# A change to a kernel

A Trainium2 kernel in Tile. Each change is traced through the code before it is run; then its result is given, and at the end why.

## The inputs

From the reference program:

~~~python
D_MODEL = 1024
BATCH = 1
SEQ = 256
DEPTH = 2
GRID_W = 64
CTX_LEN = 256
ATT_HEADS = 8
ATT_HEAD_DIM = 64
ATT_QK_DIM = ATT_HEADS * 2 * ATT_HEAD_DIM
ATT_V_DIM = ATT_HEADS * 2 * ATT_HEAD_DIM
Q_BLOCK = 128
ROPE_BASE = 10000.0
ROPE_PAIRS = ATT_HEAD_DIM // 4
SSD_D_INNER = 2 * D_MODEL
SSD_HEAD_DIM = 64
SSD_HEADS = SSD_D_INNER // SSD_HEAD_DIM
SSD_GROUPS = 8
SSD_STATE = 128
SSD_CONV = 5
SSD_CHUNK = 128
SSD_CONV_DIM = SSD_D_INNER + 2 * SSD_GROUPS * SSD_STATE
D_FF = 4 * D_MODEL
N_BRANCH = 2
N_MOD = 6
IN_DIM = 2 * ATT_QK_DIM + ATT_V_DIM + SSD_D_INNER + SSD_CONV_DIM + 2 * SSD_HEADS + N_BRANCH * D_MODEL
kernel_name = 'hybrid_diffattn_ssd_dit_trunk'
~~~

The reference program's inputs, by name, type and shape:

~~~text
x: float32 [1, 256, 1024]
c: float32 [1, 1024]
ctx: float32 [1, 256, 1024]
c_ctx: float32 [1024]
ada_w: float32 [2, 1024, 6144]
ada_b: float32 [2, 6144]
norm_mix_g: float32 [2, 1024]
w_in: float32 [2, 1024, 11328]
conv_w: float32 [2, 5, 4096]
conv_b: float32 [2, 4096]
dt_bias_f: float32 [2, 32]
dt_bias_b: float32 [2, 32]
a_log_f: float32 [2, 32]
a_log_b: float32 [2, 32]
ssd_d: float32 [2, 32]
ssd_norm_g: float32 [2, 2048]
lambda_q1: float32 [2, 64]
lambda_k1: float32 [2, 64]
lambda_q2: float32 [2, 64]
lambda_k2: float32 [2, 64]
attn_subln_g: float32 [2, 128]
w_attn_o: float32 [2, 1024, 1024]
w_ssd_o: float32 [2, 2048, 1024]
w_out: float32 [2, 1024, 1024]
norm_mlp_g: float32 [2, 1024]
w_mlp1: float32 [2, 1024, 4096]
w_mlp2: float32 [2, 4096, 1024]
final_norm_g: float32 [1024]
~~~

## The kernel

This version passes the check below. Parts that the changes do not touch are left out, as marked.

~~~python
import math
from contextlib import ExitStack, nullcontext
import numpy as np
import concourse.bass as bass
import concourse.tile as tile
from concourse import mybir
from concourse._compat import with_exitstack
F32 = mybir.dt.float32
F32R = mybir.dt.float32r
BF16 = mybir.dt.bfloat16
I32 = mybir.dt.int32
AF = mybir.ActivationFunctionType
ALU = mybir.AluOpType
AX = mybir.AxisListType
PSUM = bass.MemoryType.PSUM
DRAM = bass.MemoryType.DRAM
P = 128
D = 1024
KD = D // P
SEQ = 256
TOK = 512
NT = 4
DEPTH = 2
G = 8
HPG = 4
HD = 64
KF = 4
NV = 8 + 8 + 16 + 160 + 32 + 16 + 1 + 48
VB = 288
EARLY = (0, 1, 2, 8, "c", "x", 3, "x", 5, 9, 6, -1, 10, -2, 11, -3, 7, 4, -4, 12, -5, 13, -6, 14, -7, 15, -8)
POOLF = ((6, 0), (6, 1), (7, 0), (7, 1))
HDVE = ((6, 1), (7, 0), (7, 1))
LATER = (((6, 0), (9, 1), (10, 0), (10, 1), (-5, 0), (-5, 1)), ((6, 1), (11, 0), (11, 1), (4, 0)), ((7, 0), (4, 1), (12, 0), (-6, 0), (12, 1)),
         ((7, 1), (13, 0), (-7, 0), (13, 1), (-6, 1)), ((14, 0), (14, 1)), ((15, 0), (15, 1), (-7, 1)), (), ())
@with_exitstack
def trunk(ctx, tc, x_in, c_in, c_col, ada_w, wt, wb, pv, rows, consts, fin_g, out):
    nc = tc.nc
    V, A, PE, GP = nc.vector, nc.scalar, nc.tensor, nc.gpsimd
    pool = lambda name, bufs=1, **kw: ctx.enter_context(tc.tile_pool(name=name, bufs=bufs, **kw))
    cp = pool("cp")
    wp = pool("wp")
    hp = pool("hp")
    sp = pool("sp")
    dp = pool("dp", space=DRAM)
    pp = pool("pp", bufs=3, space=PSUM)
    pm = pool("pm", bufs=5, space=PSUM)
    onecol = cp.tile([P, 1], F32, name="onecol")
    V.memset(onecol, 1.0)
    cact_d = dp.tile([P, 2, D], F32, name="cact_d")
    modcs = []
    for l in range(DEPTH):
        modcs.append(cp.tile([P, 48, 2], F32, name=f"modc{l}"))
    def S_tile(i, n=TOK):
        return sp.tile([P, n], F32, tag=f"S{i}", name=f"S{i}")
    def raw_tile(src, n):
        raw = wp.tile([P, n], F32, tag="raw", name="raw", bufs=3)
        nc.sync.dma_start(raw, src)
        return raw
    def load_w(src, n=D, split=False):
        raw = raw_tile(src, n)
        hi = wp.tile([P, n], F32R, tag="whi", name="whi", bufs=3)
        A.copy(hi, raw)
        lo = wp.tile([P, n], F32R, tag="wlo", name="wlo", bufs=3)
        m = n // 2 if split else n
        GP.tensor_sub(lo[:, :m], raw[:, :m], hi[:, :m].bitcast(F32))
        if split:
            V.tensor_sub(lo[:, m:], raw[:, m:], hi[:, m:].bitcast(F32))
        return hi, lo
    def mm3(ps, w, xs, cols, first=True, last=True):
        hi, lo = w
        c = slice(*cols)
        nk = len(xs)
        for k, (xh, xl) in enumerate(xs):
            ks = slice(k * P, (k + 1) * P)
            PE.matmul(ps[:, c], lhsT=hi[:, ks], rhs=xh[:, c], start=first and k == 0, stop=False)
            PE.matmul(ps[:, c], lhsT=hi[:, ks], rhs=xl[:, c], start=False, stop=False)
            end = PE.matmul(ps[:, c], lhsT=lo[:, ks], rhs=xh[:, c], start=False, stop=last and k == nk - 1)
        return end
    def rsqrt_small(pl, y, x, shp):
        t = pl.tile(shp, F32, tag="nwt", name="nwt", bufs=2)
        V.tensor_scalar(t.bitcast(I32), x.bitcast(I32), 1, None, op0=ALU.logical_shift_right)
        V.tensor_scalar(y.bitcast(I32), t.bitcast(I32), -1.0, float(0x5F3759DF), op0=ALU.mult, op1=ALU.add)
        V.tensor_scalar(x, x, -0.5, None, op0=ALU.mult)
        for _ in range(3):
            V.tensor_mul(t, y, y)
            V.tensor_mul(t, t, x)
            V.scalar_tensor_tensor(out=y, in0=t, scalar=1.5, in1=y, op0=ALU.add, op1=ALU.mult)
    last_y = [None]
    def traced(engine):
        return next(i for i in reversed(nc.cur_bb.bb.instructions) if i.engine == engine)
    def behind(ins):
        return tc.issue_after(ins.ins) if ins is not None else nullcontext()
    def rstd_cols(pl, parts, T, scale, eps, table=False, mid=None, pin=None):
        nt = T // P
        pss = []
        for t in range(nt):
            pss.append(pm.tile([P, 1], F32, tag="m", name="ps_ss"))
        with behind(pin):
            for i, a in enumerate(parts):
                for t in range(nt):
                    PE.matmul(pss[t], lhsT=a[:, t * P:(t + 1) * P], rhs=onecol, start=i == 0, stop=i == len(parts) - 1)
        if mid:
            mid()
        m = pl.tile([P, nt], F32, tag="nm", name="nm", bufs=2)
        y = pl.tile([P, nt], F32, tag="ny", name="ny", bufs=2)
        for t in range(nt):
            V.tensor_scalar(m[:, t:t + 1], pss[t], scale, eps, op0=ALU.mult, op1=ALU.add)
        if table:
            r = pl.tile([P, nt], F32, tag="nr", name="nr", bufs=2)
            A.activation(r, m, AF.Sqrt)
            V.tensor_scalar(m, m, -0.5, None, op0=ALU.mult)
            V.reciprocal(y, r)
            V.tensor_mul(r, y, y)
            V.tensor_mul(r, r, m)
            last_y[0] = V.scalar_tensor_tensor(out=y, in0=r, scalar=1.5, in1=y, op0=ALU.add, op1=ALU.mult)
        else:
            rsqrt_small(pl, y, m, [P, nt])
        return y
    def rstd_rows(y, T, pin=None):
        pb = pm.tile([P, T], F32, tag="m", name="ps_bc")
        with behind(pin):
            for t in range(T // P):
                PE.matmul(pb[:, t * P:(t + 1) * P], lhsT=y[:, t:t + 1].to_broadcast([P, P]), rhs=ident,
                          start=True, stop=True)
        return pb
    def rstd_bc(pl, parts, T, scale, eps, table=False, mid=None):
        return rstd_rows(rstd_cols(pl, parts, T, scale, eps, table, mid), T)
    def sumsq(accs, src, T, f):
        if f == 0:
            A.activation(accs, src, AF.Square)
            return [accs]
        sq = t1.tile([P, T], F32, tag="ht", name="sq", bufs=3)
        A.activation(sq, src, AF.Square)
        if f == KD - 1:
            return [accs, sq]
        V.tensor_add(accs, accs, sq)
        return [accs]
    def ada(pl, ca, l, tiles, streams, split=(), load=None):
        for f in tiles:
            raw = (load or raw_tile)(ada_w[l, f], D)
            for s in streams:
                jt = "jka" if f in split else "jkv"
                junk = pl.tile([P, D], BF16, tag=jt, name=jt)
                if f in split:
                    pr = pl.tile([P, D], F32, tag="prod", name="prod", bufs=3)
                    GP.tensor_mul(pr, raw, ca[:, s, :])
                    A.activation(junk, pr, AF.Copy, scale=0.5, accum_out=modcs[l][:, f, s:s + 1])
                else:
                    V.tensor_tensor_reduce(out=junk, in0=raw, in1=ca[:, s, :], scale=0.5, scalar=0.0,
                                           op0=ALU.mult, op1=ALU.add, accum_out=modcs[l][:, f, s:s + 1])
    def ada_bias(l, f0, f1, ns):
        V.tensor_tensor(modcs[l][:, f0:f1, 0:ns], modcs[l][:, f0:f1, 0:ns],
                        pvs[l][:, 241 + f0:241 + f1].unsqueeze(2).to_broadcast([P, f1 - f0, ns]), op=ALU.add)
    def h_tiles():
        hs = []
        for k in range(KD):
            hi = hp.tile([P, TOK], F32R, tag=f"hh{k}", name=f"hh{k}")
            lo = hp.tile([P, TOK], F32R, tag=f"hl{k}", name=f"hl{k}")
            hs.append((hi, lo))
        return hs
    def norm_h(hs, xs, rb, sc, bi, s, k, dve=False):
        a, b = s * SEQ, s * SEQ + SEQ
        hi, lo = hs[k]
        t = t1.tile([P, SEQ], F32, tag="ht", name="ht", bufs=3)
        V.scalar_tensor_tensor(out=t, in0=xs[k][:, a:b], scalar=sc, in1=rb, op0=ALU.mult, op1=ALU.mult)
        if dve:
            A.activation(hi[:, a:b], t, AF.Identity, bias=bi)
            V.scalar_tensor_tensor(out=lo[:, a:b], in0=t, scalar=bi, in1=hi[:, a:b].bitcast(F32), op0=ALU.add, op1=ALU.subtract)
        else:
            A.activation(t, t, AF.Identity, bias=bi)
            A.copy(hi[:, a:b], t)
            GP.tensor_sub(lo[:, a:b], t, hi[:, a:b].bitcast(F32))
    def make_h(pl, hs, xs, rb, aff, bof, s, k):
        norm_h(hs, xs, rb, aff[:, k, s:s + 1], bof[:, k, s:s + 1], s, k)
    def affine(l, f0, g0, ns):
        a = npool.tile([P, KD, 2], F32, tag=f"aff{f0}{l}", name=f"aff{f0}{l}")
        V.scalar_tensor_tensor(out=a[:, :, 0:ns], in0=modcs[l][:, f0:f0 + 8, 0:ns], scalar=1.0,
                               in1=pvs[l][:, g0:g0 + 8].unsqueeze(2).to_broadcast([P, KD, ns]), op0=ALU.add, op1=ALU.mult)
        return a
    npool = ctx.enter_context(tc.tile_pool(name="np", bufs=1))
    cst = cp.tile([P, 8 * P + 544], F32, name="cst")
# ... lines 182 to 187 left out
    for l in range(DEPTH):
        pvs.append(cp.tile([P, NV], F32, name=f"pv{l}"))
    fing = cp.tile([P, KD], F32, name="fing")
    def load_consts():
        nc.sync.dma_start(cst[:, P:], consts[:, P:])
        nc.sync.dma_start(pvs[1], pv[1])
        nc.sync.dma_start(fing, fin_g)
    def v_mm(psv, toks, k, hi, lo, r, n):
        xh, xl = hs[k]
        for t in toks:
            ts_ = slice(t * P, (t + 1) * P)
            ps = psv[t]
            PE.matmul(ps[:, :n], lhsT=xh[:, ts_], rhs=hi[:, r], start=k == 0, stop=False)
            PE.matmul(ps[:, :n], lhsT=xl[:, ts_], rhs=hi[:, r], start=False, stop=False)
            end = PE.matmul(ps[:, :n], lhsT=xh[:, ts_], rhs=lo[:, r], start=False, stop=k == KD - 1)
        return end
    def v_ps(t):
        return pm.tile([P, TOK], F32, tag="m", name="ps_v")
    t1 = ctx.enter_context(tc.tile_pool(name="t1", bufs=1))
    first = len(nc.cur_bb.bb.instructions)
    with tc.tile_pool(name="t0", bufs=1) as t0:
        cact = t0.tile([P, 2, D], F32, name="cact")
        orow = t0.tile([1, P], F32, name="orow")
        V.memset(orow, 1.0)
        crs = []
        for s in range(2):
            cr = t0.tile([1, D], F32, name=f"cr{s}")
            nc.sync.dma_start(cr, c_in[s:s + 1, :])
            crs.append(cr)
        ccol = t0.tile([P, KD, 2], F32, name="ccol")
        nc.sync.dma_start(ccol, c_col)
        aws, wvs = {}, {}
        def early(f):
            aws[f] = t0.tile([P, D], F32, tag="eraw", name="eraw", bufs=10)
            nc.sync.dma_start(aws[f], ada_w[0, f])
        def early_w(k):
            wvs[k] = t0.tile([P, 512], F32, tag="wraw", name="wraw", bufs=6)
            nc.sync.dma_start(wvs[k], wb[0, :, k * 512:(k + 1) * 512])
        xs = []
        for i in EARLY:
            if i == "x":
                for k in range(len(xs), len(xs) + 4):
                    t = S_tile(k)
                    nc.sync.dma_start(t, x_in[:, k, :])
                    xs.append(t)
            elif i == "c":
                nc.sync.dma_start(ident, consts[:, 0:P])
# ... lines 235 to 239 left out
        ro = t0.tile([1, P], F32R, name="ro")
        A.copy(ro, orow)
        cth = t0.tile([P, KD, 2], F32, name="cth")
        warm = t0.tile([P, 1], F32, name="warm")
        pcs = []
        for s in range(2):
            for h in range(2):
                hs_ = slice(h * 512, h * 512 + 512)
                ch = t0.tile([1, 512], F32R, tag="ch", name="ch", bufs=2)
                A.copy(ch, crs[s][:, hs_])
                cl = t0.tile([1, 512], F32R, tag="cl", name="cl", bufs=2)
                V.tensor_sub(cl, crs[s][:, hs_], ch.bitcast(F32))
                pc = pm.tile([P, 512], F32, tag="m", name="ps_c")
# ... lines 253 to 259 left out
        def cact_bc(i):
            s, hs_, pc = pcs[i]
            ct = t0.tile([P, 512], F32, tag="ct", name="ct", bufs=2)
            A.activation(ct, pc, AF.Tanh, scale=0.5)
            V.scalar_tensor_tensor(out=cact[:, s, hs_], in0=ct, scalar=1.0, in1=pc, op0=ALU.add, op1=ALU.mult)
        am, prods = {}, {}
        def am_tile(f):
            if f not in am:
                am[f] = t0.tile([P, 2], F32, name=f"am{f}")
            return am[f]
        def ttr(f, s):
            junk = t0.tile([P, D], BF16, tag="jkv", name="jkv")
            V.tensor_tensor_reduce(out=junk, in0=aws[f], in1=cact[:, s, :], scale=0.5, scalar=0.0,
                                   op0=ALU.mult, op1=ALU.add, accum_out=am_tile(f)[:, s:s + 1])
        def prod(f, s):
            prods[f, s] = t0.tile([P, D], F32, tag="prod", name="prod", bufs=3)
            GP.tensor_mul(prods[f, s], aws[f], cact[:, s, :])
        def pacc(f, s):
            junk = t0.tile([P, D], BF16, tag="jka", name="jka")
            A.activation(junk, prods[f, s], AF.Copy, scale=0.5, accum_out=am_tile(f)[:, s:s + 1])
        def fix(f):
            m = am[f]
            if f < KD:
                V.tensor_scalar(m, m, ab0[:, f:f + 1], None, op0=ALU.add)
            else:
                V.tensor_scalar(m, m, ng0[:, f - KD:f - KD + 1], gb[:, f - KD:f - KD + 1], op0=ALU.mult, op1=ALU.add)
        pa = pp.tile([2, 512], F32, tag="pp", name="ps_ad")
        def shifts(q0, q1):
            for q in range(q0, q1):
                PE.matmul(pa, lhsT=ccol[:, q, :], rhs=aws[q // 2][:, (q % 2) * 512:(q % 2) * 512 + 512],
                          start=q == 0, stop=q == KD - 1)
        acc = t0.tile([P, TOK], F32, name="acc0")
        def square(k):
            if k == 0:
                A.activation(acc, xs[0], AF.Square)
            else:
                sq = t0.tile([P, TOK], F32, tag="sq", name="sq", bufs=3)
                A.activation(sq, xs[k], AF.Square)
                V.tensor_add(acc, acc, sq)
# ... lines 299 to 311 left out
        gb = t0.tile([P, KD], F32, name="gb")
        V.scalar_tensor_tensor(out=gb, in0=ab0[:, 8:16], scalar=1.0, in1=ng0, op0=ALU.add, op1=ALU.mult)
# ... lines 314 to 316 left out
        sh = t0.tile([2, 512], F32, name="sh")
        A.copy(sh, pa)
        pt = pp.tile([P, 4, 2], F32, tag="pp", name="ps_at")
        def shift_cols():
            for f in range(4):
                PE.transpose(pt[:, f, :], sh[:, f * P:(f + 1) * P], ident[0:2, 0:2])
        rb = rstd_bc(t0, [acc], TOK, 1.0 / D, 1e-6, table=True, mid=shift_cols)
        am03 = t0.tile([P, 4, 2], F32, name="am03")
        V.tensor_tensor(am03, pt, ab0[:, 0:4].unsqueeze(2).to_broadcast([P, 4, 2]), op=ALU.add)
        for f in range(4):
            am[f] = am03[:, f, :]
        rbs2 = [rb[:, 0:SEQ], rb[:, SEQ:TOK]]
        ttr(9, 0)
        hs = h_tiles()
        v0 = [v_ps(t) for t in range(NT)]
        for k in range(KD):
            hi = wp.tile([P, 512], F32R, tag="whi", name="whi", bufs=3)
            A.copy(hi, wvs[k])
            lo = wp.tile([P, 512], F32R, tag="wlo", name="wlo", bufs=3)
            GP.tensor_sub(lo, wvs[k], hi.bitcast(F32))
            for s in range(2):
                norm_h(hs, xs, rbs2[s], am[8 + k][:, s:s + 1], am[k][:, s:s + 1], s, k, dve=(k, s) in HDVE)
            v_mm(v0, range(NT), k, hi, lo, slice(0, 512), 512)
            for f, s in LATER[k]:
                if f < 0:
                    pacc(-f, s)
                elif (f, s) in POOLF:
                    prod(f, s)
                else:
                    ttr(f, s)
                if s == 1 and (f < 0 or (f, s) not in POOLF):
                    fix(abs(f))
        startup = nc.cur_bb.bb.instructions[first:]
        load_consts()
        nc.sync.dma_start(cact_d, cact)
    prev = {}
    for i in startup:
        if i.engine in prev:
            tc.add_manual_dep(i, prev[i.engine], mybir.DependencyInfo(mybir.DependencyClass.NoSync, mybir.DependencyReason.DATA),
# ... lines 356 to 359 left out
    for l in range(DEPTH):
        full = l < DEPTH - 1
        T = TOK if full else SEQ
        ntq = T // P
        chunks = (2, 3, 0, 1) if full else (0, 1)
        lam_init = 0.8 - 0.6 * math.exp(-0.3 * l)
        widx = [0]
        def next_w(split=False):
            i = widx[0]
            widx[0] += 1
            return load_w(wt[l, i], split=split)
        lay = ExitStack()
        lp = lay.enter_context(tc.tile_pool(name=f"lp{l}", bufs=1))
        pvl = pvs[l]
        nmg, nlg, sng = pvl[:, 0:8], pvl[:, 8:16], pvl[:, 16:32]
        cw, cb, dch, subg = pvl[:, 32:192], pvl[:, 192:224], pvl[:, 224:240], pvl[:, 240:241]
        modc = modcs[l]
        if l:
            x_spill = []
            for k in range(KD):
                d = dp.tile([P, T], F32, tag=f"xd{k}", name=f"xd{k}")
                nc.sync.dma_start(d, xs[k][:, :T])
                x_spill.append(d)
        ph = ExitStack()
        wk = ph.enter_context(tc.tile_pool(name=f"wk{l}", bufs=1))
        def tmp(tag="th", bufs=2, n=TOK):
            return wk.tile([P, n], F32, tag=tag, name=tag, bufs=bufs)
        after = ExitStack()
        if l == 0:
            for i in tails.values():
                if i.engine != nc.sync.engine:
                    after.enter_context(tc.issue_after(i))
        rowt = tmp("es", 4)[:, 0:384]
        nc.sync.dma_start(rowt, rows[l])
        lamp = tmp("es", 4)[:, 0:128].rearrange("p (a c) -> p a c", a=2)
        rl = rowt[:, 128:384].rearrange("p (a b c) -> p a b c", a=2, b=2)
        V.tensor_mul(lamp, rl[:, :, 0, :], rl[:, :, 1, :])
        lams = wk.tile([P, 2], F32, name="lams")
        V.tensor_reduce(lams, lamp, axis=AX.X, op=ALU.add)
        A.activation(lams, lams, AF.Exp)
        neglam = wk.tile([P, 1], F32, name="neglam")
        V.scalar_tensor_tensor(out=neglam, in0=lams[:, 1:2], scalar=-lam_init, in1=lams[:, 0:1],
                               op0=ALU.add, op1=ALU.subtract)
        subs = wk.tile([P, 1], F32, name="subs")
# ... lines 404 to 406 left out
        def vtile(t, half):
            vt[t][half] = S_tile(2 * t + half)
            return vt[t][half]
        def v_half0(toks_, after=None):
            v0 = {t: v_ps(t) for t in toks_}
            for k in range(0, KD, 2):
                hi, lo = load_w(wb[l, :, k * 512:(k + 2) * 512], split=True)
                for i in range(2):
                    end = v_mm(v0, toks_, k + i, hi, lo, slice(i * 512, i * 512 + 512), 512)
                if after:
                    after(k // 2, end)
            for t in toks_:
                A.copy(vtile(t, 0), v0[t])
        if l == 0:
            for t in range(NT):
                A.copy(vtile(t, 0), v0[t])
        else:
            n = norms[1]
            v_half0((0, 1), lambda f, end: n.cols(end) if f == 0 else n.rows(end) if f == 1 else n.make(range(4 * f - 8, 4 * f - 4)))
            v_half0((2, 3))
        for j in range(2):
            psv = {t: (pm if t % 2 else pp).tile([P, TOK], F32, tag="m" if t % 2 else "pp", name="ps_v") for t in range(NT)}
            for a, b in ((0, 3), (3, 6), (6, 8)):
                o = KD * 512 + j * KD * VB + a * VB
                hi, lo = load_w(wb[l, :, o:o + (b - a) * VB], n=(b - a) * VB, split=True)
                for k in range(a, b):
                    v_mm(psv, range(NT), k, hi, lo, slice((k - a) * VB, (k - a + 1) * VB), VB)
            for t in range(NT):
                ps = psv[t]
                if j == 0:
                    V.tensor_add(u[:, t, :], ps[:, 0:64], rowt[:, 0:64])
                    A.copy(vtile(t, 1)[:, 0:VB - 64], ps[:, 64:VB])
                else:
                    A.copy(vt[t][1][:, VB - 64:512], ps[:, :VB])
        after.close()
        def t256(tag, bufs):
            return tmp(tag, bufs)[:, :NT * 64].rearrange("p (t h) -> p t h", t=NT)
# ... lines 444 to 446 left out
        V.scalar_tensor_tensor(out=e, in0=u, scalar=-1.0, in1=u, op0=ALU.mult, op1=ALU.max)
        A.activation(e, e, AF.Exp, scale=-1.0)
        V.tensor_scalar(s2, e, 2.0, None, op0=ALU.add)
# ... lines 450 to 456 left out
        V.tensor_scalar(u, u, 0.0, None, op0=ALU.max)
        V.tensor_scalar(e, e, 2.0, None, op0=ALU.mult)
        V.tensor_mul(dt, dt, e)
        V.tensor_add(dt, dt, u)
        ea = wk.tile([P, 64], F32, name="ea")
# ... lines 462 to 465 left out
        ecs = wk.tile([P, NT, 64], F32, name="ecs")
        wst = wk.tile([P, NT, 64], F32, name="wst")
        cdec = wk.tile([P, NT, 64], F32, name="cdec")
        for dst, mf, mb in ((ecs, Um, Lm), (wst, SLm, SUm), (cdec, ones, ones)):
            ps = pm.tile([P, NT, 64], F32, tag="m", name="ps_cs")
# ... lines 471 to 474 left out
        for d in range(2):
            ps = pm.tile([P, NT, P], F32, tag="m", name="ps_ct")
# ... lines 477 to 481 left out
            csr = wk.tile([P, NT, P], F32R, name=f"csr{d}")
# ... lines 483 to 485 left out
            lt = wk.tile([P, NT, P], F32R, name=f"lt{d}")
# ... lines 487 to 495 left out
        V.tensor_scalar(ecs, ecs, 0.5, None, op0=ALU.mult)
        dt4 = wk.tile([P, NT, 64], F32, name="dt4")
        V.tensor_scalar(dt4, dt, 0.25, None, op0=ALU.mult)
        dch5 = wk.tile([P, 16], F32, name="dch5")
        V.tensor_scalar(dch5, dch, 0.5, None, op0=ALU.mult)
        sng5 = lp.tile([P, 16], F32, name="sng5")
        V.tensor_scalar(sng5, sng, 0.5, None, op0=ALU.mult)
        ssacc = npool.tile([P, TOK], F32, tag="acc", name="ssacc")[:, :T]
        yz_d, att_d = [], []
        def proj(n, split=False, name="ps_p"):
            w = next_w(split)
            ps = pp.tile([P, TOK], F32, tag="pp", name=name)
            mm3(ps, w, hs, (0, n))
            return ps
        def conv_silu(ps, wi, n, tag, bufs):
            ns = n // SEQ
            a = wk.tile([P, TOK], F32, tag=tag, name=tag, bufs=bufs)
# ... lines 513 to 525 left out
        def mixer(g, x2, b2, c2, qts):
            half, hc = g // 4, (g % 4) * P
            s0a = wk.tile([P, 4], F32, tag="s0a", name="s0a", bufs=2)
            ssa = wk.tile([P, 4], F32, tag="ssa", name="ssa", bufs=2)
            osb = wk.tile([P, 4, P], F32, tag="osb", name="osb", bufs=1)
# ... lines 531 to 533 left out
            def span(t):
                return (0, TOK) if t < 2 else (SEQ, SEQ)
            def scores(t):
                koff, nk = span(t)
                es = []
                mx = wk.tile([P, 4], F32, tag="mx", name="mx", bufs=4)
                for c in range(2):
                    ps = pm.tile([P, TOK], F32, tag="m", name="ps_sc")
# ... lines 542 to 558 left out
            def atr(t):
                koff, nk = span(t)
                pt = pm.tile([P, TOK], F32, tag="m", name="ps_at")
                for kt in range(nk // P):
                    PE.transpose(pt[:, kt * P:(kt + 1) * P], ets[t][:, kt * P:(kt + 1) * P], ident)
                aT = tmp("aT", 2)
                A.copy(aT[:, :nk], pt[:, :nk])
                ats[t] = aT
            def pvm(t):
                koff, nk = span(t)
                po = pm.tile([P, P], F32, tag="m", name="ps_o")
                for kt in range(nk // P):
                    PE.matmul(po, lhsT=ats[t][:, kt * P:(kt + 1) * P], rhs=vt[kt + koff // P][half][:, hc:hc + P],
                              start=kt == 0, stop=kt == nk // P - 1)
                A.activation(osb[:, t, :], po, AF.Square, accum_out=ssa[:, t:t + 1])
                A.copy(osb[:, t, :], po)
            def onorm():
                n = slice(0, ntq)
                y = wk.tile([P, 4], F32, tag="ya", name="ya", bufs=2)
                V.scalar_tensor_tensor(out=s0a[:, n], in0=s0a[:, n], scalar=1e-6, in1=s0a[:, n], op0=ALU.mult, op1=ALU.mult)
                V.scalar_tensor_tensor(out=s0a[:, n], in0=ssa[:, n], scalar=1.0 / P, in1=s0a[:, n], op0=ALU.mult, op1=ALU.add)
                rsqrt_small(wk, y[:, n], s0a[:, n], [P, ntq])
                for t in tq:
                    A.activation(osb[:, t, :], osb[:, t, :], AF.Copy, scale=y[:, t:t + 1])
            def oT():
                pt = pm.tile([P, TOK], F32, tag="m", name="ps_oT")
                for t in tq:
                    PE.transpose(pt[:, t * P:(t + 1) * P], osb[:, t, :], ident)
                if g % 2 == 0:
                    att_d.append(dp.tile([P, 2, T], F32, tag=f"att{g // 2}", name=f"att{g // 2}"))
                ao = tmp("yz", 1)
                A.activation(ao[:, :T], pt[:, :T], AF.Copy, scale=subs)
                nc.sync.dma_start(att_d[g // 2][:, g % 2, :], ao[:, :T])
            xtok = wk.tile([P, NT, 2 * P], F32, tag="xtok", name="xtok")
            btok = wk.tile([P, NT, P], F32, tag="btok", name="btok")
# ... lines 594 to 596 left out
            ysb = wk.tile([P, ntq, HPG, HD], F32, tag="ysb", name="ysb")
            y1 = wk.tile([P, 2, T], F32, tag="y1", name="y1")
            def toks():
                for i in range(2):
                    pt = pm.tile([P, NT, P], F32, tag="m", name="ps_xt")
                    for t in range(NT):
                        PE.transpose(pt[:, t, :], x2[i][:, t * P:(t + 1) * P], ident)
                    A.mul(xtok[:, :, i * P:(i + 1) * P], pt, 0.5)
                pt = pm.tile([P, NT, P], F32, tag="m", name="ps_bt")
                for t in range(NT):
                    PE.transpose(pt[:, t, :], b2[:, t * P:(t + 1) * P], ident)
                A.mul(btok, pt, 0.5)
            def xdec(t, d):
                xd = wk.tile([P, HPG, HD], F32, tag="xd", name="xd", bufs=2)
                V.tensor_tensor(xd, xtok[:, t, :].rearrange("p (h e) -> p h e", h=HPG),
                                wst[:, t, hf if d == 0 else hb].unsqueeze(2).to_broadcast([P, HPG, HD]), op=ALU.mult)
                xds[t, d] = xd
            def state(t, d, nxt):
                ps = pm.tile([P, HPG, HD], F32, tag="m", name="ps_st")
                PE.matmul(ps, lhsT=btok[:, t, :], rhs=xds[t, d], start=True, stop=True)
                hh = hf if d == 0 else hb
                if nxt not in Hs:
                    Hs[nxt] = wk.tile([P, 2, HPG, HD] if nxt < 2 else [P, HPG, HD], F32, tag=f"H{nxt}", name=f"H{nxt}")
                H = Hv(nxt, d)
                if t == (2, 3)[d]:
                    A.copy(H, ps)
                else:
                    V.tensor_tensor(H, Hv(t, d), cdec[:, t, hh].unsqueeze(2).to_broadcast([P, HPG, HD]), op=ALU.mult)
                    V.tensor_add(H, H, ps)
            def Hv(t, d):
                return Hs[t][:, d] if t < 2 else Hs[t]
            def rbuild(t):
                for d in range(2):
                    R = wk.tile([P, HPG, P], F32R, tag="R", name="R", bufs=4)
                    for h in range(HPG):
                        GP.tensor_scalar(R[:, h, :], csrs[d][:, t, :].bitcast(F32), ind[:, 4 * g + h:4 * g + h + 1], 1.0,
                                         op0=ALU.mult, op1=ALU.mult)
                    Rs.setdefault(t, []).append(R)
            def cbm(t):
                tk = slice(t * P, (t + 1) * P)
                pcb = pm.tile([P, P], F32, tag="m", name="ps_cb")
                PE.matmul(pcb, lhsT=b2[:, tk], rhs=c2[:, tk], start=True, stop=True)
                cbu = wk.tile([P, P], F32, tag="cbu", name="cbu", bufs=2)
                V.tensor_mul(cbu, pcb, Um)
                cbl = wk.tile([P, P], F32, tag="cbl", name="cbl", bufs=2)
                V.tensor_mul(cbl, pcb, Lm)
                M = wk.tile([P, HPG, P], F32, tag="M", name="M", bufs=2)
# ... lines 644 to 648 left out
            def seg(t):
                E = wk.tile([P, HPG, P], F32, tag="E", name="E", bufs=1)
                pss = []
                for d in range(2):
                    pse = pm.tile([P, HPG, P], F32, tag="m", name="ps_sg")
                    PE.matmul(pse, lhsT=lts[d][:, t, :], rhs=Rs[t][d], start=True, stop=True)
                    pss.append(pse)
                A.copy(E, pss[0])
                V.tensor_tensor(E, E, pss[1], op=ALU.min)
                A.activation(E, E, AF.Exp)
                V.tensor_mul(Ms[t], Ms[t], E)
            def ych(t):
                tk = slice(t * P, (t + 1) * P)
                M = Ms[t]
                py = pm.tile([P, 2, P], F32, tag="m", name="ps_y")
# ... lines 664 to 668 left out
                pz = pm.tile([P, 2, HPG, HD], F32, tag="m", name="ps_z")
# ... lines 670 to 682 left out
            def yout():
                yd = dp.tile([P, 2, T], F32, tag=f"yz{g}", name=f"yz{g}")
                for i in range(2):
                    pt = pm.tile([P, TOK], F32, tag="m", name="ps_yT")
# ... lines 687 to 727 left out
        def step():
            for gen in list(live):
                if next(gen, 0) == 0:
                    live.remove(gen)
        def rope(raw, qk):
# ... lines 733 to 738 left out
            q0 = wk.tile([P, 2, TOK], F32R, tag="q0", name="q0")
            q1 = wk.tile([P, 2, TOK], F32R, tag="q1", name="q1")
            kl = wk.tile([P, TOK], F32R, tag="kl", name="kl")
# ... lines 742 to 750 left out
        def zproj(g):
            z2s[g] = []
            for i in range(2):
                step()
                ps = proj(T)
                t = tmp()
                A.activation(t[:, :T], ps[:, :T], AF.Tanh, scale=0.5)
                z = wk.tile([P, T], F32, tag=f"z2{i}", name=f"z2{i}")
                V.scalar_tensor_tensor(out=z, in0=t[:, :T], scalar=1.0, in1=ps[:, :T], op0=ALU.add, op1=ALU.mult)
                z2s[g].append(z)
        for g in range(G):
# ... lines 762 to 770 left out
            qk = wk.tile([P, 2, TOK], F32, tag="qk", name="qk", bufs=1)
            for i in range(2):
                step()
                n = T if i == 0 else TOK
                ps = proj(n)
                A.copy(raw[:, i, :], ps[:, 0:SEQ])
                if n > SEQ:
                    A.copy(qk[:, i, SEQ:], ps[:, SEQ:])
            qts = rope(raw, qk)
            if g:
# ... lines 781 to 784 left out
        for f in range(KD):
            step()
            ps = proj(T, not full)
            t = S_tile(f, T)
            A.activation(t, ps[:, :T], AF.Tanh, scale=0.5)
            m1.append(t)
        while live:
# ... lines 792 to 794 left out
        hpool = late.enter_context(tc.tile_pool(name=f"hpool{l}", bufs=1))
        todo = []
        if full:
            lt_pool = late.enter_context(tc.tile_pool(name="late", bufs=1))
            cact = lt_pool.tile([P, 2, D], F32, name="cact2")
            nc.sync.dma_start(cact, cact_d)
            todo = [(0, f, (0, 1)) for f in range(16, 48)] + [(1, f, (0, 1)) for f in range(16)]
            todo += [(1, f, (0,)) for f in range(16, 48)]
        def late_raw(src, n):
            raw = lt_pool.tile([P, n], F32, tag="araw", name="araw", bufs=2)
            nc.sync.dma_start(raw, src)
            return raw
        def more_ada(n=1):
            for _ in range(min(n, len(todo))):
                al, f, st = todo.pop(0)
                with tc.issue_after(traced(V.engine)):
                    ada(lt_pool, cact, al, (f,), st, load=late_raw)
        gp = ExitStack()
        gpool = gp.enter_context(tc.tile_pool(name=f"gp{l}", bufs=2))
        yp = gp.enter_context(tc.tile_pool(name=f"yp{l}", bufs=1))
        def pair_split(r, dst, scale):
            for i in range(2):
                rv = r[:, i * T:(i + 1) * T]
                if scale is not None:
                    V.tensor_scalar(rv, rv, scale[:, i:i + 1], None, op0=ALU.mult)
                hi, lo = dst(i)
                A.copy(hi, rv)
                (V if i == 0 else GP).tensor_sub(lo, rv, hi.bitcast(F32))
                yield hi, lo
        def big(tag, k):
            hi = yp.tile([P, T], F32R, tag=f"{tag}h{k}", name=f"{tag}h{k}")
            lo = yp.tile([P, T], F32R, tag=f"{tag}l{k}", name=f"{tag}l{k}")
            return hi, lo
        def yz_load(j):
            r = raw_tile(yz_d[j].rearrange("p a t -> p (a t)"), 2 * T)
            return pair_split(r, lambda i: big("B" if j < 4 else "A", (2 * j + i) % 8), sng5[:, 2 * j:2 * j + 2])
        tgs, att, yzs = [], [], []
        for f in range(KD):
            ps = proj(T, not full)
            t = yp.tile([P, T], F32, name=f"gs{f}")
            A.activation(t, ps[:, :T], AF.Tanh, scale=0.5)
            tgs.append(t)
            if f % 2:
                j = f // 2
                r = raw_tile(att_d[j].rearrange("p a t -> p (a t)"), 2 * T)
                att += pair_split(r, lambda i: big('A', 2 * j + i), None)
            more_ada()
        ycol = rstd_cols(lp, [ssacc], T, 0.25 / 2048.0, 1e-6)
        for f in range(KD):
            w = next_w(not full)
            pa = pp.tile([P, TOK], F32, tag="pp", name="ps_ao")
            end = mm3(pa, w, att, (0, T))
            V.scalar_tensor_tensor(out=m1[f], in0=m1[f], scalar=1.0, in1=pa[:, :T], op0=ALU.add, op1=ALU.mult)
            if f < 4:
                yzs += yz_load(f)
            more_ada()
            if f == 4:
                rbs = rstd_rows(ycol, T, pin=end)
                for i in range(KD):
                    V.scalar_tensor_tensor(out=tgs[i], in0=tgs[i], scalar=1.0, in1=rbs, op0=ALU.add, op1=ALU.mult)
        mg = []
        for q in range(2):
            for f in range(KD):
                pa = pp.tile([P, TOK], F32, tag="pp", name="ps_so")
                mm3(pa, next_w(not full), yzs[8 * q:8 * q + 8], (0, T))
                t = gpool.tile([P, T], F32, tag="gt", name="gt")
                V.tensor_mul(t, tgs[f], pa[:, :T])
                if q == 0:
                    more_ada()
                    GP.tensor_add(m1[f], m1[f], t)
                    if f < 4:
                        yzs += yz_load(4 + f)
                else:
                    V.tensor_add(t, t, m1[f])
                    hi, lo = big("B", f)
                    A.copy(hi, t)
                    V.tensor_sub(lo, t, hi.bitcast(F32))
                    mg.append((hi, lo))
        if full:
            ada_bias(0, 16, 40, 2)
        segs = [(0, 0, SEQ)] + ([(1, SEQ, TOK)] if full else [])
        ns = len(segs)
        mod2h = lp.tile([P, KD, ns], F32, name="mod2h")
        V.tensor_scalar(mod2h, modc[:, 16:24, 0:ns], 0.5, None, op0=ALU.mult)
        aff2 = affine(l, 32, 8, ns)
        ml = ExitStack()
        xs = []
        for f in range(KD):
            xt = S_tile(f, T)
            nc.sync.dma_start(xt, x_spill[f])
            xs.append(xt)
        hs = h_tiles()
        w0 = widx[0]
        def resid(racc, s, gate, xs_in, tag, after=None):
            a, b = s * SEQ, s * SEQ + SEQ
            acc = racc[:, a:b]
            parts = None
            for f in range(KD):
                w = next_w(True)
                ps = pp.tile([P, TOK], F32, tag="pp", name=tag)
                end = mm3(ps, w, xs_in, (a, b))
                if after:
                    after(f, end)
                V.scalar_tensor_tensor(out=xs[f][:, a:b], in0=ps[:, a:b], scalar=gate[:, f, s:s + 1], in1=xs[f][:, a:b],
                                       op0=ALU.mult, op1=ALU.add)
                parts = sumsq(acc, xs[f][:, a:b], SEQ, f)
            return parts
        class Norm:
            def __init__(self, parts, s, aff, bof):
                self.parts, self.s, self.aff, self.bof = parts, s, aff, bof
            def cols(self, end=None):
                self.y = rstd_cols(t1, self.parts, SEQ, 1.0 / D, 1e-6, table=True, pin=end)
            def rows(self, end=None):
                self.rb = rstd_rows(self.y, SEQ, pin=end)
            def make(self, ks):
                for k in ks:
                    make_h(t1, hs, xs, self.rb, self.aff, self.bof, self.s, k)
            def hidden(self, f, end):
                if f == 0:
                    self.cols(end)
                elif f == 1:
                    self.rows(end)
                else:
                    self.make(((0, 1), (2,), (3,), (4,), (5,), (6, 7))[f - 2])
        norms = []
        racc = npool.tile([P, TOK], F32, tag="acc", name="racc")[:, :T]
        for s in range(ns):
            widx[0] = w0
            norms.append(Norm(resid(racc, s, mod2h, mg, "ps_out", norms[0].hidden if s else None), s, aff2, modc[:, 24:32, :]))
        if not full:
            norms[0].cols()
            norms[0].rows()
            norms[0].make(range(KD))
        gp.close()
        mp = ml.enter_context(tc.tile_pool(name=f"mp{l}", bufs=1))
        for q in range(KF):
            rs = []
            pss = {}
            nsplit = 4 if q == 0 and full else 0
            w0 = widx[0]
            for j in range(nsplit):
                pss[j] = (pp if j < 3 else pm).tile([P, TOK], F32, tag="pp" if j < 3 else "m", name="ps_h")
                end = mm3(pss[j], next_w(True), hs, (0, SEQ))
                if j == 0:
                    norms[1].cols(end)
                elif j == 1:
                    norms[1].rows(end)
                else:
                    norms[1].make(range(4 * j - 8, 4 * j - 4))
            widx[0] = w0
            for j in range(8):
                if j < nsplit:
                    ps = pss[j]
                    mm3(ps, next_w(True), hs, (SEQ, TOK))
                else:
                    ps = proj(T, not full)
                r = mp.tile([P, T], F32, tag="r", name="r", bufs=3)
                V.tensor_scalar(r, ps[:, :T], 0.0, None, op0=ALU.max)
                V.tensor_mul(r, r, ps[:, :T])
                hi = mp.tile([P, TOK], F32R, tag=f"rh{j}", name=f"rh{j}", bufs=2)
                lo = mp.tile([P, TOK], F32R, tag=f"rl{j}", name=f"rl{j}", bufs=2)
                A.copy(hi[:, :T], r)
                V.tensor_sub(lo[:, :T], r, hi[:, :T].bitcast(F32))
                rs.append((hi, lo))
                if q == 0 and j >= 4:
                    more_ada(2)
                elif j < 7:
                    more_ada()
            if full and q == 0:
                ada_bias(0, 40, 48, 2)
            if q < KF - 1:
                for f in range(KD):
                    w = next_w(not full)
                    ps = pp.tile([P, TOK], F32, tag="pp", name="ps_m2")
                    mm3(ps, w, rs, (0, T))
                    for s, a, b in segs:
                        V.scalar_tensor_tensor(out=xs[f][:, a:b], in0=ps[:, a:b], scalar=modc[:, 40 + f, s:s + 1],
                                               in1=xs[f][:, a:b], op0=ALU.mult, op1=ALU.add)
                    more_ada()
            else:
                if full:
                    ada_bias(1, 0, 16, 2)
                    ada_bias(1, 16, 48, 1)
                    aff1 = affine(1, 8, 0, 2)
                    hs = h_tiles()
                w0 = widx[0]
                norms = []
                racc = npool.tile([P, TOK], F32, tag="acc", name="racc")[:, :T]
                for s in range(ns):
                    widx[0] = w0
                    n = Norm(resid(racc, s, modc[:, 40:48, :], rs, "ps_m2", norms[0].hidden if s else None), s,
                             aff1 if full else None, modcs[1][:, 0:8, :])
                    norms.append(n)
        if not full:
            norms[0].cols()
            norms[0].rows()
            for f in range(KD):
                V.scalar_tensor_tensor(out=xs[f], in0=xs[f], scalar=fing[:, f:f + 1], in1=norms[0].rb, op0=ALU.mult, op1=ALU.mult)
                nc.sync.dma_start(out[:, f, :], xs[f])
        ml.close()
        late.close()
        lay.close()
def _tiles(w):
    kt, n = w.shape[0] // P, w.shape[1] // P
    return w.reshape(kt, P, n, P).transpose(2, 1, 0, 3)
def _layout(inp):
    f = lambda a: np.ascontiguousarray(np.asarray(a))
    inp = {k: np.asarray(v) for k, v in inp.items()}
    cols = lambda a: a.reshape(-1, P).T
    arr = {}
    xc = np.concatenate([inp["x"][0], inp["ctx"][0]], 0)
# ... lines 1006 to 1012 left out
    for l in range(DEPTH):
# ... lines 1014 to 1039 left out
        pvs.append(np.concatenate([
            cols(inp["norm_mix_g"][l]), cols(inp["norm_mlp_g"][l]), cols(inp["ssd_norm_g"][l]), cw,
            cols(inp["conv_b"][l]), cols(np.repeat(inp["ssd_d"][l], HD)), cols(inp["attn_subln_g"][l]),
            cols(inp["ada_b"][l])], 1))
        rw = np.concatenate([inp["dt_bias_f"][l], inp["dt_bias_b"][l], inp["a_log_f"][l], inp["a_log_b"][l],
                             inp["lambda_q1"][l], inp["lambda_k1"][l], inp["lambda_q2"][l], inp["lambda_k2"][l]])
# ... lines 1046 to 1049 left out
    masks = [r == cidx, r <= cidx, r >= cidx, r > cidx, r < cidx, r >= 0 * cidx]
    tok = np.arange(SEQ)
    inv = np.float32(10000.0) ** (-np.arange(16, dtype=np.float32) / 16)
    ang = np.concatenate([(tok // 64).astype(np.float32)[:, None] * inv, (tok % 64).astype(np.float32)[:, None] * inv], 1)
    cs, sn = np.cos(ang).T, np.sin(ang).T
    arr["consts"] = f(np.concatenate([m.astype(np.float32) for m in masks]
                                     + [np.tile(cs, (4, 1)), np.concatenate([-sn, sn, -sn, sn], 0), np.tile(np.eye(32), (4, 1))]
# ... lines 1057 to 1059 left out
_ORDER = ["x_in", "c_in", "c_col", "ada_w", "wt", "wb", "pv", "rows", "consts", "fin_g"]
def kernel(**inputs):
    import concourse.bacc as bacc
    from concourse.bass_utils import run_bass_kernel_spmd
    arr = _layout(inputs)
    nc = bacc.Bacc("TRN2", target_bir_lowering=False, num_devices=1)
    args = [nc.dram_tensor(n, arr[n].shape, mybir.dt.from_np(arr[n].dtype), kind="ExternalInput").ap() for n in _ORDER]
    out = nc.dram_tensor("out", (P, KD, SEQ), F32, kind="ExternalOutput").ap()
    with tile.TileContext(nc) as tc:
        trunk(tc, *args, out)
    r = run_bass_kernel_spmd(nc, [arr], core_ids=[0])
    o = r.results[0]["out"]
    return np.ascontiguousarray(o.transpose(1, 0, 2).reshape(D, SEQ).T)[None]
~~~

## The check

Each version is built for the chip and then run in the instruction-level simulator with its race detector on. The run must end, and the outputs must be finite and agree with the reference within bounds. A version can fail by a data race, a semaphore race, a deadlock, NaN or inf, wrong values, a read of memory that it has not written, or a refusal by the build. The simulator fills memory that was never written with NaN and refuses most reads of bytes that still belong to an earlier tile. Tile gives a tile its slot at its first write; tiles of one tag take their slots in the order in which the code first writes them, while other ready work may be reordered; a deadlock over slots is found when the kernel is built. The race detector takes semaphore waits and drains, with what follows from them, as order. Queue order serves between TensorE's matmuls and transposes, except in the row-tile case below; on another engine it does not order a compute instruction's write after an earlier compute instruction's read, whatever the distance. It also counts as data races, when nothing orders them, two engines on one PSUM bank and 32-partition quadrant, reads included; two matmuls from different row tiles of one tiling mode into one bank and quadrant; and two Pool instructions in which different Q7 cores both read or both write the same 16 partitions, the cores being counted from each operand's start partition. A wait on an engine's compute instruction covers its earlier compute instructions. Most reads of SBUF or PSUM bytes last written under another tensor's name are refused, padding included.

## Change 1, to the kernel above

~~~diff
--- before.py
+++ after.py
@@ -170,8 +170,8 @@
             A.activation(t, t, AF.Identity, bias=bi)
             A.copy(hi[:, a:b], t)
             GP.tensor_sub(lo[:, a:b], t, hi[:, a:b].bitcast(F32))
-    def make_h(pl, hs, xs, rb, aff, bof, s, k):
-        norm_h(hs, xs, rb, aff[:, k, s:s + 1], bof[:, k, s:s + 1], s, k)
+    def make_h(pl, hs, xs, rb, aff, bof, s, k, dve=False):
+        norm_h(hs, xs, rb, aff[:, k, s:s + 1], bof[:, k, s:s + 1], s, k, dve)
     def affine(l, f0, g0, ns):
         a = npool.tile([P, KD, 2], F32, tag=f"aff{f0}{l}", name=f"aff{f0}{l}")
         V.scalar_tensor_tensor(out=a[:, :, 0:ns], in0=modcs[l][:, f0:f0 + 8, 0:ns], scalar=1.0,
@@ -825,8 +825,14 @@
             hi = yp.tile([P, T], F32R, tag=f"{tag}h{k}", name=f"{tag}h{k}")
             lo = yp.tile([P, T], F32R, tag=f"{tag}l{k}", name=f"{tag}l{k}")
             return hi, lo
+        def spilled(src):
+            if full:
+                return raw_tile(src, 2 * T)
+            r = yp.tile([P, 2 * T], F32, tag="yraw", name="yraw", bufs=3)
+            nc.sync.dma_start(r, src)
+            return r
         def yz_load(j):
-            r = raw_tile(yz_d[j].rearrange("p a t -> p (a t)"), 2 * T)
+            r = spilled(yz_d[j].rearrange("p a t -> p (a t)"))
             return pair_split(r, lambda i: big("B" if j < 4 else "A", (2 * j + i) % 8), sng5[:, 2 * j:2 * j + 2])
         tgs, att, yzs = [], [], []
         for f in range(KD):
@@ -836,7 +842,7 @@
             tgs.append(t)
             if f % 2:
                 j = f // 2
-                r = raw_tile(att_d[j].rearrange("p a t -> p (a t)"), 2 * T)
+                r = spilled(att_d[j].rearrange("p a t -> p (a t)"))
                 att += pair_split(r, lambda i: big('A', 2 * j + i), None)
             more_ada()
         ycol = rstd_cols(lp, [ssacc], T, 0.25 / 2048.0, 1e-6)
@@ -859,7 +865,7 @@
                 mm3(pa, next_w(not full), yzs[8 * q:8 * q + 8], (0, T))
                 t = gpool.tile([P, T], F32, tag="gt", name="gt")
                 V.tensor_mul(t, tgs[f], pa[:, :T])
-                if q == 0:
+                if q == 0 or (f % 2 == 0):
                     more_ada()
                     GP.tensor_add(m1[f], m1[f], t)
                     if f < 4:
@@ -906,9 +912,9 @@
                 self.y = rstd_cols(t1, self.parts, SEQ, 1.0 / D, 1e-6, table=True, pin=end)
             def rows(self, end=None):
                 self.rb = rstd_rows(self.y, SEQ, pin=end)
-            def make(self, ks):
+            def make(self, ks, dve=False):
                 for k in ks:
-                    make_h(t1, hs, xs, self.rb, self.aff, self.bof, self.s, k)
+                    make_h(t1, hs, xs, self.rb, self.aff, self.bof, self.s, k, dve and k % 2)
             def hidden(self, f, end):
                 if f == 0:
                     self.cols(end)
@@ -924,7 +930,7 @@
         if not full:
             norms[0].cols()
             norms[0].rows()
-            norms[0].make(range(KD))
+            norms[0].make(range(KD), True)
         gp.close()
         mp = ml.enter_context(tc.tile_pool(name=f"mp{l}", bufs=1))
         for q in range(KF):
@@ -940,7 +946,7 @@
                 elif j == 1:
                     norms[1].rows(end)
                 else:
-                    norms[1].make(range(4 * j - 8, 4 * j - 4))
+                    norms[1].make(range(4 * j - 8, 4 * j - 4), True)
             widx[0] = w0
             for j in range(8):
                 if j < nsplit:
@@ -956,9 +962,7 @@
                 A.copy(hi[:, :T], r)
                 V.tensor_sub(lo[:, :T], r, hi[:, :T].bitcast(F32))
                 rs.append((hi, lo))
-                if q == 0 and j >= 4:
-                    more_ada(2)
-                elif j < 7:
+                if 3 <= j < 6 if q == 0 else j < 7:
                     more_ada()
             if full and q == 0:
                 ada_bias(0, 40, 48, 2)
@@ -978,19 +982,32 @@
                     aff1 = affine(1, 8, 0, 2)
                     hs = h_tiles()
                 w0 = widx[0]
+                xgs = {}
+                def scaled(f, end):
+                    if f:
+                        xgs[f - 1] = xg = mp.tile([P, T], F32, name=f"xg{f - 1}")
+                        A.activation(xg, xs[f - 1], AF.Copy, scale=fing[:, f - 1:f])
                 norms = []
                 racc = npool.tile([P, TOK], F32, tag="acc", name="racc")[:, :T]
                 for s in range(ns):
                     widx[0] = w0
-                    n = Norm(resid(racc, s, modc[:, 40:48, :], rs, "ps_m2", norms[0].hidden if s else None), s,
+                    hook = norms[0].hidden if s else None if full else scaled
+                    n = Norm(resid(racc, s, modc[:, 40:48, :], rs, "ps_m2", hook), s,
                              aff1 if full else None, modcs[1][:, 0:8, :])
                     norms.append(n)
         if not full:
             norms[0].cols()
             norms[0].rows()
-            for f in range(KD):
-                V.scalar_tensor_tensor(out=xs[f], in0=xs[f], scalar=fing[:, f:f + 1], in1=norms[0].rb, op0=ALU.mult, op1=ALU.mult)
-                nc.sync.dma_start(out[:, f, :], xs[f])
+            rb = mp.tile([P, T], F32, name="rbf")
+            A.copy(rb, norms[0].rb)
+            for f in (7, 0, 3, 1, 2, 5, 4, 6):
+                if f == 7:
+                    V.scalar_tensor_tensor(out=xs[f], in0=xs[f], scalar=fing[:, f:f + 1], in1=norms[0].rb, op0=ALU.mult, op1=ALU.mult)
+                elif f in (0, 2):
+                    GP.tensor_mul(xgs[f], xgs[f], rb)
+                else:
+                    V.tensor_mul(xgs[f], xgs[f], norms[0].rb)
+                nc.sync.dma_start(out[:, f, :], xgs.get(f, xs[f]))
         ml.close()
         late.close()
         lay.close()
~~~

### Trace

**Step 1. The hunks in order.**
- `make_h` passes a new `dve` flag to `norm_h`.
- `spilled`: at layer 0 it still uses `raw_tile` (tag `raw`, 3 slots). At layer 1 it uses a new tag `yraw` in `yp`, `[P, 512]` F32, 3 slots. The `att_d` and `yz_d` loads use it.
- In the `ps_so` loop, the branch condition `q == 0` becomes `q == 0 or (f % 2 == 0)`. This touches `m1`, `yzs`, tags `Ah*`/`Al*`, `mg` and the `more_ada` count.
- `Norm.make` gets `dve`, effective for odd `k`; two callers pass True.
- MLP loop: `more_ada` calls for `q == 0` change to j = 3, 4, 5.
- Last layer: hook `scaled` fills `xgs` (tiles `xg0`..`xg6` in `mp`).
- Final output: new `rbf`, a new order of `f`, and multiplies on V or GP.

**Step 2. The dve path.** `dve and k % 2` gives False, 0 or 1. With 1, `norm_h` writes `hi = Identity(t + bi)` and then `lo = (t + bi) - hi` on VectorE. Every operand is an SBUF tile: `t` is written by the preceding V op, and `bi` is a `[P, 1]` column. HDVE already takes that path with the same shapes. The result is the same split, so nothing breaks here.

**Step 3. `spilled`.** For layer 1, T = 256, so each slot is 2 KiB and three come to 6 KiB. Layer 1 has no `late` pool (`cact2` alone is 8 KiB there) and its `yp` tiles are half size, so growth is small against the room gained. Each `r` is written by its DMA before `pair_split` reads it. The views `r[:, i*T:(i+1)*T]` end at 512. In bounds.

**Step 4. `ps_so` loop, q = 0.** All eight trips take the first branch, as before: `GP.tensor_add(m1[f], m1[f], t)`, and for f < 4 `yzs += yz_load(4 + f)`. Afterwards `yzs` has 8 + 8 = 16 entries.

**Step 5. The same loop, q = 1.**
- f = 0: the condition is true. `more_ada()` runs, `m1[0]` gains `t`, and `yz_load(4)` runs again. The `else` branch, with `mg.append((hi, lo))`, is skipped.
- f = 1: `else`; `mg` gets its first entry.
- f = 2: the first branch again, with `yz_load(6)`.
- f = 7: `else`.

So `mg` ends with four entries, from f = 1, 3, 5, 7. Then `resid(racc, s, mod2h, mg, "ps_out", ...)` calls `mm3`, where `nk = len(xs)` is 4. Weight blocks 0..3 are multiplied with activation blocks 1, 3, 5, 7, and blocks 4..7 never enter. The group still has `start` at k = 0 and `stop` at k = 3, so the sum is finite and wrong. This alone makes the values wrong in both layers.

**Step 6. Does the extra `yz_load` at q = 1 deadlock?** `yz_load(4)` wants new tiles with tags `Ah0`, `Al0`, `Ah1`, `Al1`, whose one slot holds `yzs[8]` and `yzs[9]`. Those are read by the matmuls of f = 1..7. The new write must await f = 7. Do those matmuls need the new tiles? No: `yzs[8:16]` is unchanged. At layer 0 the waiting raw tiles of f = 0 and f = 2 hold two `raw` slots, and the third serves the weights of f = 3..7 in turn. At layer 1 they sit in `yraw`. No cycle is visible, given that other ready work may pass the blocked copies.

**Step 7. Counting `more_ada` at layer 0.** `todo` starts with `(0, f, (0, 1))` for f = 16..47, which is 32 items, and each call pops one.
- `gs` loop: 8 calls, f 16..23.
- `ps_ao` loop: 8 calls, f 24..31.
- `ps_so`, q = 0: 8 calls, f 32..39.
- `ps_so`, q = 1: 4 calls (f = 0, 2, 4, 6), giving columns 40..43.

`ada_bias(0, 16, 40, 2)` reads columns 16..39, all written.

**Step 8. MLP q = 0.** The line is `if 3 <= j < 6 if q == 0 else j < 7:`, read as `(3 <= j < 6)` when q is 0. Trips j = 0, 1, 2 give none; j = 3, 4, 5 give columns 44, 45, 46; j = 6, 7 give none. The total is 28 + 3 = 31 calls. The old code gave 24 + 4 + 8 = 36. Item 32, column 47, is still in `todo`. The `nsplit` loop before makes no call.

**Step 9. The reader.** Next comes `ada_bias(0, 40, 48, 2)`, which is `V.tensor_tensor(modcs[0][:, 40:48, 0:2], modcs[0][:, 40:48, 0:2], ...)`. It reads column 47. Is that column written elsewhere? EARLY and LATER reach tile 15 at most, `modcs[0]` has no memset in the printed lines, and `todo` is created only here. The first writer of column 47 is the `more_ada()` of the `ps_m2` trip f = 0 at q = 0, traced after this read. Tile tracks the later write as following it. So the VectorE read meets bytes never written, filled with NaN, on every schedule. Column 47 is later overwritten without its bias.

**Step 10. Final output.** `scaled` at f = 1..7 makes `xg0`..`xg6` after `xs[f-1]` got its residual. f = 7 keeps `xs[7]`, and `xgs.get(7, xs[7])` returns it. `GP.tensor_mul` takes only SBUF tiles, since `rb` is the `rbf` copy; V takes one PSUM input. The new tiles add 8 KiB at layer 1. Legal and equal in value.

**Step 11. Weighing.** Two certain faults stand. The four-entry `mg` gives finite wrong values, seen only when outputs are compared. The read of `modcs[0][:, 47, :]` before any write is met during the layer 0 MLP, before any comparison. The forecast is failure by a read of never-written memory, with NaN as its nearest other form and wrong values behind it.

Verdict before the run: it reads memory that it has not written, or goes out of bounds (chance of passing: 2 in 100).

### Result

The version read memory that it had not written, or went out of bounds.

~~~text
RuntimeError: Attempt to read data for sbuf tensor modc0_78 (id: 7) accessed memory that's partially uninitialized
~~~

## Trying a fix

Step 9 found it: modc0 in the message is modcs[0], short of column 47; 78 and id 7 are mere labels. Repair needs call 32 before that bias and call 80 before layer 1's, where the change supplies 77. Step 5's branch is mended too.

~~~diff
--- before.py
+++ after.py
@@ -868,4 +868,5 @@
                 if q == 0 or (f % 2 == 0):
                     more_ada()
+                if q == 0:
                     GP.tensor_add(m1[f], m1[f], t)
                     if f < 4:
@@ -963,5 +964,5 @@
                 V.tensor_sub(lo[:, :T], r, hi[:, :T].bitcast(F32))
                 rs.append((hi, lo))
-                if 3 <= j < 6 if q == 0 else j < 7:
+                if q or 3 <= j < 7:
                     more_ada()
             if full and q == 0:
~~~

Layer 0 makes 28 calls before the MLP and 4 at j = 3 to 6, so column 47 precedes its bias. Then 24 calls in ps_m2 and 24 at q = 1 to 3 reach exactly 80, with no slack. mg gets eight entries and yzs stays at 16. The even ada calls at q = 1 remain. The yraw, xg and rbf tiles already fitted the build; an unseen race in the new final output is the main risk. Chance of passing: 90 in 100.

The patched version passed the check.

The run confirms both patched places together, so neither hunk is proven alone; the patched version was not run on a chip. The patch cures the fault, adding calls rather than waits. "the change supplies 77" is wrong: 28 + 3 + 24 + 21 = 76, four short of 80. It gives up part of the thinning, with a call at j = 6 for q = 0, and adds a new call at j = 7 for q = 1 to 3. No further printed place needs mending.

## Why change 1 failed

The rule is that each item of `todo` must be popped before the bias that reads its column; it comes from the check's refusal of reads of unwritten memory. Before the change, `more_ada(2)` protected both readers: the calls asked for 36 items by `ada_bias(0, 40, 48, 2)` and 81 by `ada_bias(1, 16, 48, 1)`, against 32 and 80.

By the code a chip would go wrong too (not run). The first `ps_m2` trip rewrites column 47 without its bias, so the gate of f = 7 lacks it, and columns 44 to 47 of `modcs[1]` are never computed. `mg` would also feed four blocks instead of eight.

The trace in hindsight. Steps 7 to 9 decided it. Recounted and holding: the 31 calls, the old 36, the `mg` entries from 1, 3, 5, 7, and 7 KiB of `xg` plus 1 KiB of `rbf`. The trace stopped the count at q = 0 of the layer 0 MLP and so missed the shortfall of 76 against 80 for `modcs[1]`. The wrong values of step 5 were not seen in any run, as the first failure came before a comparison; the patched version removes their cause. That the failing version was built and reached the simulator bears out step 6, since a deadlock over slots is found at the build. Step 9 relies on the printed `EARLY` and `LATER`, with some startup lines left out.

To carry over. When calls that drain a work list are moved or thinned out, count the calls before every reader of their results, in each layer, against the items that reader needs; and check which other statements share the edited condition.
